# A change to a kernel

A Trainium2 kernel in Tile for eight cores. Each change is traced through the code before it is run; then its result is given, and at the end why.

## The reference

~~~python
import jax, jax.numpy as jnp
from jax import lax
import numpy as np
D_MODEL = 1024
BATCH = 1
SEQ = 1024
DEPTH = 1
MEM_LEN = 256
GLA_HEADS = 4
GLA_DK = 64
GLA_DV = 128
GLA_RANK = 16
GLA_TAU = 16.0
GLA_CHUNK = 64
GLA_QK = GLA_HEADS * GLA_DK
GLA_V = GLA_HEADS * GLA_DV
FOX_HEADS = 4
FOX_HD = 128
FOX_W = FOX_HEADS * FOX_HD
FOX_BLOCK = 128
MEM_HEADS = 4
MEM_HD = 128
MEM_W = MEM_HEADS * MEM_HD
N_BRANCH = 3
BRANCH_W = 512
D_FF = -(-8 * D_MODEL // (3 * 256)) * 256
EPS = 1e-6
IN_SIZES = (GLA_QK, GLA_QK, GLA_V, GLA_V, GLA_RANK,
            FOX_W, FOX_W, FOX_W, FOX_HEADS,
            MEM_W,
            N_BRANCH * D_MODEL)
IN_WIDTH = sum(IN_SIZES)
IN_OFFSETS = tuple(int(o) for o in np.cumsum(IN_SIZES)[:-1])
kernel_name = "hybrid_gla_fox_mem_parallel_trunk"
def _rmsnorm(x, g):
    xf = x.astype(jnp.float32)
    y = xf * lax.rsqrt(jnp.mean(xf * xf, axis=-1, keepdims=True) + EPS)
    return (y * g.astype(jnp.float32)).astype(x.dtype)
def _heads(t, n):
    b, s, w = t.shape
    return t.reshape(b, s, n, w // n).transpose(0, 2, 1, 3)
def _merge(t):
    b, h, s, d = t.shape
    return t.transpose(0, 2, 1, 3).reshape(b, s, h * d)
def _gla(q, k, v, log_a):
    out_dtype = v.dtype
    b, h, s, dk = q.shape
    dv = v.shape[-1]
    c = GLA_CHUNK
    n = s // c
    qc = (q.astype(jnp.float32) * (GLA_DK ** -0.5)).reshape(b, h, n, c, dk)
    kc = k.astype(jnp.float32).reshape(b, h, n, c, dk)
    vc = v.astype(jnp.float32).reshape(b, h, n, c, dv)
    cum = jnp.cumsum(log_a.astype(jnp.float32).reshape(b, h, n, c, dk), axis=-2)
    cum_last = cum[..., -1:, :]
    q_in = qc * jnp.exp(cum)
    k_in = kc * jnp.exp(-cum)
    k_out = kc * jnp.exp(cum_last - cum)
    tril = jnp.tril(jnp.ones((c, c), dtype=bool))
    attn = jnp.where(tril, jnp.einsum('bhncd,bhnsd->bhncs', q_in, k_in), 0.0)
    o_intra = jnp.einsum('bhncs,bhnsv->bhncv', attn, vc)
    chunk_state = jnp.einsum('bhncd,bhncv->bhndv', k_out, vc)
    decay = jnp.exp(cum_last[..., 0, :])
    def step(state, inp):
        d, cs = inp
        return d[..., None] * state + cs, state
    _, s_in = lax.scan(step, jnp.zeros((b, h, dk, dv), jnp.float32),
                       (jnp.moveaxis(decay, 2, 0), jnp.moveaxis(chunk_state, 2, 0)))
    s_in = jnp.moveaxis(s_in, 0, 2)
    o_inter = jnp.einsum('bhncd,bhndv->bhncv', q_in, s_in)
    return (o_intra + o_inter).reshape(b, h, s, dv).astype(out_dtype)
def _fox(q, k, v, log_f):
    b, h, s, hd = q.shape
    nb = s // FOX_BLOCK
    scale = hd ** -0.5
    cum = jnp.cumsum(log_f, axis=-1)
    qb = jnp.moveaxis(q.reshape(b, h, nb, FOX_BLOCK, hd), 2, 0)
    cb = jnp.moveaxis(cum.reshape(b, h, nb, FOX_BLOCK), 2, 0)
    starts = jnp.arange(nb, dtype=jnp.int32) * FOX_BLOCK
    kpos = jnp.arange(s, dtype=jnp.int32)
    def block(args):
        q_i, c_i, i0 = args
        logits = (jnp.einsum('bhqd,bhkd->bhqk', q_i, k).astype(jnp.float32) * scale
                  + c_i[..., None] - cum[:, :, None, :])
        qpos = i0 + jnp.arange(FOX_BLOCK, dtype=jnp.int32)
        mask = kpos[None, :] <= qpos[:, None]
        p = jax.nn.softmax(jnp.where(mask, logits, -jnp.inf), axis=-1)
        return jnp.einsum('bhqk,bhkd->bhqd', p.astype(v.dtype), v)
    out = lax.map(block, (qb, cb, starts))
    return jnp.moveaxis(out, 0, 2).reshape(b, h, s, hd)
def _cross(q, k, v):
    logits = jnp.einsum('bhqd,bhkd->bhqk', q, k).astype(jnp.float32) * (q.shape[-1] ** -0.5)
    p = jax.nn.softmax(logits, axis=-1)
    return jnp.einsum('bhqk,bhkd->bhqd', p.astype(v.dtype), v)
def setup_float32(seed: int = 0) -> dict:
    key = jax.random.key(0)
    ks = jax.random.split(key, 24)
    L, D = DEPTH, D_MODEL
    def nrm(k, shape, scale):
        return jax.random.normal(k, shape, jnp.float32) * scale
    def gain(k, shape):
        return 1.0 + 0.02 * jax.random.normal(k, shape, jnp.float32)
    return {
        "x": nrm(ks[0], (BATCH, SEQ, D), 1.0),
        "mem": nrm(ks[1], (BATCH, MEM_LEN, D), 1.0),
        "g_mix": gain(ks[2], (L, D)),
        "w_in": nrm(ks[3], (L, D, IN_WIDTH), D ** -0.5),
        "w_gla_a2": nrm(ks[4], (L, GLA_RANK, GLA_QK), GLA_RANK ** -0.5),
        "b_gla_a": nrm(ks[5], (L, GLA_QK), 0.1),
        "g_gla_out": gain(ks[6], (L, GLA_V)),
        "b_fox_f": nrm(ks[7], (L, FOX_HEADS), 0.1),
        "g_fox_q": gain(ks[8], (L, FOX_HD)),
        "g_fox_k": gain(ks[9], (L, FOX_HD)),
        "g_mem": gain(ks[10], (L, D)),
        "w_mem_kv": nrm(ks[11], (L, D, 2 * MEM_W), D ** -0.5),
        "g_mem_q": gain(ks[12], (L, MEM_HD)),
        "g_mem_k": gain(ks[13], (L, MEM_HD)),
        "b_gate": nrm(ks[14], (L, N_BRANCH * D), 0.1),
        "w_branch": nrm(ks[15], (L, N_BRANCH, BRANCH_W, D), BRANCH_W ** -0.5),
        "w_out": nrm(ks[16], (L, D, D), D ** -0.5),
        "g_ffn": gain(ks[17], (L, D)),
        "w_ffn_gate": nrm(ks[18], (L, D, D_FF), D ** -0.5),
        "w_ffn_up": nrm(ks[19], (L, D, D_FF), D ** -0.5),
        "w_ffn_down": nrm(ks[20], (L, D_FF, D), D_FF ** -0.5),
    }
def reference_float32(x, mem, g_mix, w_in, w_gla_a2, b_gla_a, g_gla_out, b_fox_f, g_fox_q, g_fox_k,
              g_mem, w_mem_kv, g_mem_q, g_mem_k, b_gate, w_branch, w_out,
              g_ffn, w_ffn_gate, w_ffn_up, w_ffn_down):
    for l in range(DEPTH):
        h = _rmsnorm(x, g_mix[l])
        proj = h @ w_in[l]
        (gq, gk, gv, gg, ga1, fq, fk, fv, ff, mq, bg) = jnp.split(proj, IN_OFFSETS, axis=-1)
        log_a = jax.nn.log_sigmoid((ga1 @ w_gla_a2[l] + b_gla_a[l]).astype(jnp.float32)) / GLA_TAU
        o_gla = _gla(_heads(gq, GLA_HEADS), _heads(gk, GLA_HEADS), _heads(gv, GLA_HEADS),
                     _heads(log_a, GLA_HEADS))
        o_gla = _rmsnorm(o_gla, g_gla_out[l].reshape(GLA_HEADS, 1, GLA_DV))
        y_gla = _merge(o_gla) * jax.nn.silu(gg)
        log_f = jax.nn.log_sigmoid((ff + b_fox_f[l]).astype(jnp.float32)).transpose(0, 2, 1)
        o_fox = _fox(_rmsnorm(_heads(fq, FOX_HEADS), g_fox_q[l]),
                     _rmsnorm(_heads(fk, FOX_HEADS), g_fox_k[l]),
                     _heads(fv, FOX_HEADS), log_f)
        y_fox = _merge(o_fox)
        mkv = _rmsnorm(mem, g_mem[l]) @ w_mem_kv[l]
        mk, mv = jnp.split(mkv, 2, axis=-1)
        o_mem = _cross(_rmsnorm(_heads(mq, MEM_HEADS), g_mem_q[l]),
                       _rmsnorm(_heads(mk, MEM_HEADS), g_mem_k[l]),
                       _heads(mv, MEM_HEADS))
        y_mem = _merge(o_mem)
        gates = jax.nn.sigmoid(bg + b_gate[l])
        merged = None
        for i, y_b in enumerate((y_gla, y_fox, y_mem)):
            term = gates[..., i * D_MODEL:(i + 1) * D_MODEL] * (y_b @ w_branch[l, i])
            merged = term if merged is None else merged + term
        x = x + merged @ w_out[l]
        h2 = _rmsnorm(x, g_ffn[l])
        x = x + (jax.nn.silu(h2 @ w_ffn_gate[l]) * (h2 @ w_ffn_up[l])) @ w_ffn_down[l]
    return x
_drawn_inputs = setup_float32
def setup_float32(seed=0):
    import zlib
    import numpy as np
    out = dict(_drawn_inputs(seed))
    spreads = {}
    factors = {'g_mix': 3.068,
     'b_gla_a': 3.701,
     'g_gla_out': 8.0,
     'b_fox_f': 5.207,
     'g_fox_q': 8.0,
     'g_fox_k': 8.0,
     'g_mem': 8.0,
     'g_mem_q': 8.0,
     'g_mem_k': 8.0,
     'b_gate': 3.035,
     'g_ffn': 11.713}
    for name, (base, spread) in spreads.items():
        noise = np.random.default_rng([zlib.crc32(name.encode()), seed]).standard_normal(out[name].shape)
        drawn = base * np.exp(spread * noise) if base else spread * noise
        out[name] = __import__('jax').numpy.asarray(drawn.astype(out[name].dtype))
    for name, factor in factors.items():
        out[name] = (out[name] * factor).astype(out[name].dtype)
    return out
def setup_inputs():
    return {k: jnp.asarray(v).astype(jnp.bfloat16) for k, v in setup_float32(0).items()}
def reference(**inputs):
    out = reference_float32(**{k: v.astype(jnp.float32) for k, v in inputs.items()})
    return jax.tree.map(lambda v: v.astype(jnp.bfloat16), out)
~~~

## The kernel

This version passes the check below. Parts that the changes do not touch are left out, as marked.

~~~python
from contextlib import ExitStack
import ml_dtypes
import numpy as np
import concourse.bass as bass
from concourse import mybir
from concourse.kernels.custom_comms.operand import get_peer_info
from concourse.libnrt import PhysicalAddress, logical_to_physical_core_id
F32 = mybir.dt.float32
BF = mybir.dt.bfloat16
ACT = mybir.ActivationFunctionType
ALU = mybir.AluOpType
AX = mybir.AxisListType
D = 1024
# ... lines 14 to 38 left out
class Weave:
    LAT = {"PE": 0.2, "DVE": 0.13, "ACT": 0.13}
    def __init__(self, res, busy):
        self.avail = {k: [0.0] * n for k, n in res.items()}
        self.free = dict(busy)
        self.flags = {}
        self.now = 0.0
    def set(self, name, delay=0.0):
        self.flags[name] = self.now + delay
# ... lines 48 to 50 left out
    def _take(self, banks):
        best = None
        for alt in banks:
            at, ok = 0.0, True
            for t in set(alt):
# ... lines 56 to 61 left out
            if ok and (best is None or at < best[0]):
                best = (at, alt)
        return best
    def run(self, chains):
        live = [[prio, gen, 0.0, next(gen), None] for prio, gen in chains]
        while live:
            best = None
            for c in live:
                prio, _, ready, want, last = c
                if isinstance(want, str):
                    if want not in self.flags:
                        continue
                    c[2] = max(ready, self.flags[want])
                    best = (-1.0, prio, c, None)
                    break
                eng, _, banks = want
                at, alt = max(ready - (self.LAT[eng] if eng == last else 0.0), self.free[eng]), None
                if banks:
                    got = self._take(banks)
                    if got is None:
                        continue
                    at, alt = max(at, got[0]), got[1]
                if best is None or (at, prio) < best[:2]:
                    best = (at, prio, c, alt)
            at, _, c, alt = best
            if not isinstance(c[3], str):
                eng, dur, _ = c[3]
                for t in alt or ():
                    self.avail[t].remove(min(self.avail[t]))
                self.free[eng] = at + dur
                c[2] = at + dur + self.LAT[eng]
                c[4] = eng
            else:
                c[4] = None
            self.now = c[2]
            try:
                c[3] = c[1].send(alt)
            except StopIteration:
                live.remove(c)
def kernel(tc, ins, outs):
# ... lines 102 to 130 left out
    with (
        tc.sbuf_pool(name="pp", bufs=1) as pp,
        tc.psum_pool(name="ps", bufs=1) as ps,
    ):
# ... lines 135 to 141 left out
        def warm(n, after):
            t = gp_ps()
            with tc.issue_after(after.ins):
                for _ in range(n):
                    nc.tensor.matmul(t[:], lhsT=idb, rhs=hT2[:, 0, 0, :], start=True, stop=True)
        k32 = pp.tile([128, 516], F32, name="k32")
        kbf = pp.tile([128, 384], BF, name="kbf")
        tri32, sup32, tri64, sup64 = (k32[:, n * 128:(n + 1) * 128] for n in range(4))
        sel2 = k32[:, 512:514]
        idb, mqk, m01 = (kbf[:, n * 128:(n + 1) * 128] for n in range(3))
        ones32 = pp.tile([128, 128], F32, name="ones32")
        nc.gpsimd.memset(ones32[:], 1.0)
        oneb = pp.tile([128, 128], BF, name="oneb")
# ... lines 155 to 160 stand in the diff
            nc.scalar.activation(dst, src, ACT.Ln, bias=epsb[:])
            nc.scalar.activation(dst, dst, ACT.Exp, scale=-0.5)
        def rsqrt_dve(pool, dst, src):
            n = src.shape[1]
            xe = pool.tile([128, n], F32, name="nr_x", tag="nr_x", bufs=2)
            xh = pool.tile([128, n], F32, name="nr_h", tag="nr_h", bufs=2)
            t = pool.tile([128, n], F32, name="nr_t", tag="nr_t", bufs=2)
            I32 = mybir.dt.int32
            nc.vector.tensor_scalar(xe[:], src, EPS, None, ALU.add)
            nc.vector.tensor_scalar(xh[:], src, EPS, -0.5, ALU.add, ALU.mult)
            nc.vector.tensor_scalar(t[:].bitcast(I32), xe[:].bitcast(I32), 1, None, ALU.arith_shift_right)
            nc.vector.tensor_scalar(dst.bitcast(I32), t[:].bitcast(I32), -1.0, float(0x5F3759DF), ALU.mult, ALU.add)
            for _ in range(2):
# ... lines 174 to 187 left out
        hT2 = pp.tile([128, 2, 8, 512], BF, name="hT")
        hT = hT2[:, 0]
        wgu = pp.tile([128, 2, 8, 256], BF, name="wgu")
        wg = pp.tile([128, 8, 384], BF, name="wg")
        wb = pp.tile([128, 12, 128], BF, name="wb")
        vecs = pp.tile([128, 32], F32, name="vecs")
        gqk = pp.tile([128, 2], F32, name="gqk")
        hbg = pp.tile([128, 3], F32, name="hbg")
        ms = pp.tile([128, 10], F32, name="ms")
        rs = pp.tile([128, 10], F32, name="rs")
        xo = pp.tile([128, D], BF, name="xo")
        rsbc = pp.tile([128, 1024], BF, name="rsbc")
        late = ExitStack()
        with tc.sbuf_pool(name="yp", bufs=1, reuse_waits="tile") as yp, \
             tc.sbuf_pool(name="x2", bufs=1, reuse_waits="tile") as x2:
          with tc.sbuf_pool(name="x1", bufs=1, side="right") as xp:
# ... lines 204 to 207 left out
            vrow = yp.tile([32, 128], BF, name="vrow")
# ... lines 209 to 216 left out
            nc.gpsimd.memset(vrow[:], 0.0)
            for (r, nm) in ((8, "g_mem"), (16, "g_ffn")):
                nc.gpsimd.dma_start(vrow[r:r + 8, :], ins[nm][0].rearrange("(k p) -> k p", p=128))
            for (r, nm) in ((27, "g_fox_q"), (28, "g_fox_k"), (29, "g_mem_q"), (30, "g_mem_k"), (31, "g_gla_out")):
                nc.gpsimd.dma_start(vrow[r:r + 1, :], ins[nm][:, :])
# ... lines 222 to 224 left out
            whd = xp.tile([128, 8, 913], BF, name="whd")
            wsrc = w_in.rearrange("(k p) f -> p k f", p=128)
            def load_head(dst, off, n, mul):
                with nc.allow_non_contiguous_dma(reason="one forget-gate column"):
                    wload(whd[:, :, dst:dst + n], wsrc[:, :, bass.ds(h * mul + off, n)])
# ... lines 230 to 233 left out
            wload(k32[:], t32[:])
# ... lines 235 to 240 left out
            nc.scalar.dma_start(
                vrow[24:27, :],
# ... lines 243 to 250 left out
            wkv = xp.tile([128, 8, 256], BF, name="wkv")
            msrc = ins["w_mem_kv"][0].rearrange("(k p) f -> p k f", p=128)
            wload(wkv[:, :, 0:128], msrc[:, :, bass.ds(h * 128, 128)])
            wload(wkv[:, :, 128:256], msrc[:, :, bass.ds(h * 128 + 512, 128)])
# ... lines 255 to 259 left out
            gmix_t = pp.tile([128, 8], F32, name="gmix_t")
            gmix, gmem, gffn = gmix_t[:], vecs[:, 8:16], vecs[:, 16:24]
# ... lines 262 to 280 left out
            dge = yp.tile([128, 6, 128], BF, name="dge")
            def eps_diag(a, b, o):
                t = yp.tile([128, 4], F32, name="epc", tag="epc", bufs=2)
                nc.vector.tensor_scalar(t[:, 0:b - a], ms[:, a:b], EPS, EPS, ALU.add, ALU.mult)
                for n in range(b - a):
                    nc.vector.tensor_scalar(dge[:, o + n, :], idb, t[:, n:n + 1], None, ALU.mult)
# ... lines 287 to 296 left out
            kT_own = bun[:, 0:512]
# ... lines 298 to 302 left out
            lpre = yp.tile([128, 4], F32, name="lpre")
            lsuf = yp.tile([128, 4], F32, name="lsuf")
            nc.gpsimd.memset(lpre[:, 0:1], 0.0)
            nc.gpsimd.memset(lsuf[:, 3:4], 0.0)
            ncj = yp.tile([128, 4], F32, name="ncj")
            cown = yp.tile([128, 4, 3], BF, name="cown")
            qT = yp.tile([128, 2, 512], BF, name="qT")
            mqT = yp.tile([128, 2, 512], BF, name="mqT")
            memT = xp.tile([128, 8, 256], BF, name="memT")
            dg2 = xp.tile([128, 8, 128], BF, name="dg", tag="dg", bufs=1)
            p2 = yp.tile([128, 4, 400], F32, name="p2")
            gvb = yp.tile([128, 4, 144], BF, name="gvb")
            mkT = yp.tile([128, 256], BF, name="mkT")
            mv = yp.tile([128, 2, 128], BF, name="mv")
# ... lines 317 to 323 stand in the diff
            zl = xp.tile([128, 4, 64], F32, name="zl")
            la = xp.tile([128, 4, 64], F32, name="la")
            lav = la[:].rearrange("p t c -> p (t c)")
            dec = yp.tile([64, 8], F32, name="dec")
            e3 = xp.tile([128, 4, 64], F32, name="e3")
            e1 = xp.tile([128, 4, 64], F32, name="e1")
            e2 = xp.tile([128, 4, 64], F32, name="e2")
            qi = yp.tile([128, 4, 64], BF, name="qi")
            ki = yp.tile([128, 4, 64], BF, name="ki")
            ko = yp.tile([128, 2, 4, 64], BF, name="ko")
            S32 = yp.tile([64, 9, 128], F32, name="S32")
            dc = yp.tile([64, 8], F32, name="dc")
            pf = yp.tile([128, 1], F32, name="pf")
            nc.gpsimd.memset(gaT[:], 1.0)
# ... lines 338 to 352 left out
            mP = yp.tile([128, 4, 256], BF, name="mP")
            mPT = yp.tile([128, 2, 4, 128], BF, name="mPT")
            th = x2.tile([128, 4, 128], F32, name="th")
            yg = x2.tile([128, 4, 128], BF, name="yg")
            gts = x2.tile([128, 3, 1024], BF, name="gts")
            ybuf = [x2.tile([128, 8, 512], BF, name=f"ybuf{b}") for b in range(3)]
            PT = x2.tile([128, 8, 512], BF, name="PT", tag="PT", bufs=1)
            mT = pp.tile([128, 1024], BF, name="mT")
            ystack = ExitStack()
            ycc = None
            def send_y(b):
                inc = ycc.remote_dma_broadcast_einops(ybuf[b][:], yT[:, b, :], remote_sem=ycc.sems[b],
                                                      repeat="R p f -> S p R f")
# ... lines 366 to 372 stand in the diff
            V, A, T = nc.vector, nc.scalar, nc.tensor
            last_mm = []
            lns = []
            def ln_done(n=8):
                lns.append(1)
                if len(lns) == n:
                    W.set("ln")
            def c_rows():
                for j in (1, 3):
                    yield "ACT", 1.04, None
                    mean_sq(xt_own[j], j, True)
                    if j == 1:
                        yield "DVE", 1.14, None
                        mean_sq(xt_own[2], 2, False)
                yield "ACT", 0.2, None
                A.activation(rs[:, 0:4], ms[:, 0:4], ACT.Ln, bias=epsb[:])
                ln_done()
                yield "ACT", 0.1, None
                A.activation(rs[:, 0:4], rs[:, 0:4], ACT.Exp, scale=-0.5)
                W.set("rs")
                yield "DVE", 0.07, None
                V.tensor_copy(bun[:, 1036:1040], rs[:, 0:4])
                yield "DVE", 0.72, None
                eps_diag(0, 4, 0)
                W.set("dge")
            def c_vecs():
                yield "vr"
                yield "PE", 0.13, [("sm",)]
                vt = sm_ps([128, 32])
                T.matmul(vt[:], lhsT=vrow[:], rhs=idb[0:32, 0:32], start=True, stop=True)
                yield "DVE", 0.07, None
                V.tensor_copy(vecs[:], vt[:])
                W.rel("sm")
                yield "DVE", 0.3, None
                sc = HD ** -0.5
                V.scalar_tensor_tensor(gqk[:, 0:1], vecs[:, 27:28], sc, vecs[:, 28:29], mul, mul)
                V.scalar_tensor_tensor(gqk[:, 1:2], vecs[:, 29:30], sc, vecs[:, 30:31], mul, mul)
                V.tensor_scalar(hbg[:], vecs[:, 24:27], 0.5, None, mul)
                V.tensor_scalar(pf[:], mvalid[:], NEG / 2, None, ALU.is_gt)
                W.set("vecs")
            def c_proj(w, src, n, o, gain, hi, lo, needs, done):
                for f in needs[:-1]:
                    yield f
                for k in range(8):
                    _ = yield "PE", 0.265 * n / 512, [("mm",)] if k == 0 else None
                    if k == 0:
                        u = mm_ps([128, n])
                    T.matmul(u[:], lhsT=w[:, k, :], rhs=src[:, k, 0:n], start=(k == 0), stop=(k == 7))
                yield "ACT", 0.05 + 0.43 * n / 512, [("rq",)]
                sq = xp.tile([128, 512], BF, name="sq", tag="sq", bufs=2)
                A.activation(sq[:, 0:n], u[:], ACT.Square, scale=HD ** -0.5)
                yield needs[-1]
                yield "PE", 0.53 * n / 512, [("sm",)]
                ss = sm_ps([128, n])
                T.matmul(ss[:], lhsT=oneb[:], rhs=dge[:, o:o + n // 128, :].rearrange("p t c -> p (t c)"),
                         start=True, stop=False)
                T.matmul(ss[:], lhsT=oneb[:], rhs=sq[:, 0:n], start=False, stop=True)
                r = xp.tile([128, 512], F32, name="rq", tag="rq", bufs=2)
                yield "ACT", 0.05 + 0.43 * n / 512, None
                A.activation(r[:, 0:n], ss[:], ACT.Ln)
                W.rel("sm")
                ln_done()
                yield "ACT", 0.05 + 0.47 * n / 512, None
                A.activation(r[:, 0:n], r[:, 0:n], ACT.Exp, scale=-0.5)
                if lo is None:
                    yield "DVE", 0.06 + 0.54 * n / 512, None
                    V.tensor_tensor(hi, u[:], r[:, 0:n], mul)
                    W.rel("mm", "rq")
                else:
                    yield "DVE", 0.67, [("qf",)]
                    f = xp.tile([128, 512], F32, name="qf", tag="qf", bufs=1)
                    V.scalar_tensor_tensor(f[:, 0:n], u[:], gain, r[:, 0:n], mul, mul)
                    W.rel("mm", "rq")
                    yield "ACT", 0.52, None
                    A.copy(hi, f[:, 0:n])
                    yield "DVE", 0.6, None
                    V.tensor_tensor(lo, f[:, 0:n], hi, ALU.subtract)
                    W.rel("qf")
                W.set(done)
            def split3(dst, src):
                t = yp.tile([128, 4], F32, name="sp3", tag="sp3", bufs=2)
                s3 = src.unsqueeze(2)
                V.tensor_copy(dst[:, :, 0:1], s3)
                V.tensor_tensor(t[:].unsqueeze(2), s3, dst[:, :, 0:1], ALU.subtract)
                V.tensor_copy(dst[:, :, 1:2], t[:].unsqueeze(2))
                V.tensor_tensor(dst[:, :, 2:3], t[:].unsqueeze(2), dst[:, :, 1:2], ALU.subtract)
            pas = []
            def c_val():
# ... lines 461 to 465 left out
                W.set("val")
            def c_bundle():
                nonlocal ycc
                yield "fv"
                for jj in range(2):
                    for j in range(2):
# ... lines 472 to 476 left out
                        for k in range(8):
                            T.matmul(pa[:, j, :], lhsT=hT[:, k, r0:r0 + 128], rhs=whd[:, k, 384:513],
                                     start=(k == 0), stop=(k == 7), skip_group_check=True)
                yield "rs"
                W.set("pas")
# ... lines 482 to 485 left out
                A.activation(zlf[:], zf[:], ACT.Abs)
                yield "ACT", 0.1, None
                A.activation(zlf[:], zlf[:], ACT.Exp, scale=-1.0)
                yield "ACT", 0.1, None
                A.activation(zlf[:], zlf[:], ACT.Ln, bias=1.0)
                ln_done()
                yield "DVE", 0.07, None
                V.scalar_tensor_tensor(lf[:], zf[:], 0.0, zlf[:], ALU.min, ALU.subtract)
                for j in range(3):
                    yield "DVE", 0.07, None
                    V.tensor_tensor(lpre[:, j + 1:j + 2], lpre[:, j:j + 1], lf[:, j:j + 1], add)
                    yield "DVE", 0.07, None
                    V.tensor_tensor(lsuf[:, 2 - j:3 - j], lsuf[:, 3 - j:4 - j], lf[:, 3 - j:4 - j], add)
# ... lines 499 to 506 stand in the diff
                yield "fkd"
                yield "val"
                to_partner(1, kvo[:], bun[:], 6000)
                to_partner(0, hT2[:, 1], hT2[:, 0], 4000)
                pstack.close()
                ycc = ystack.enter_context(tc.collective(
                    replica_groups=RG, shared_outs=[t[:] for t in ybuf] + [T_oth[:]], sems=4))
                W.set("kvo", 5.0)
                W.set("hTo", 9.5)
                yield "DVE", 0.07, None
                V.tensor_scalar(ncj[:], cps[:, 0, :], -1.0, None, mul)
                W.rel("sm")
                yield "DVE", 0.5, None
                split3(cown, ncj[:])
                W.set("cown")
            def c_scale():
                yield "rs"
                for hf in range(2):
# ... lines 525 to 534 left out
                    T.matmul(rb[:], lhsT=oneb[:], rhs=dg.rearrange("p t c -> p (t c)"), start=True, stop=True)
# ... lines 536 to 538 left out
                    W.set(f"rb{hf}")
            def c_gproj():
                yield "gl"
                for j in range(4):
                    for k in range(8):
# ... lines 544 to 546 left out
                        T.matmul(pa[:], lhsT=hT[:, k, j * 128:(j + 1) * 128], rhs=whd[:, k, 513:785],
# ... lines 548 to 555 left out
                W.set("gvb")
            def c_ggate():
                yield "gg"
# ... lines 559 to 561 left out
                for j in range(4):
                    if j:
                        yield "PE", 0.55, None
                    for k in range(8):
                        T.matmul(pa[:, j, :], lhsT=hT[:, k, j * 128:(j + 1) * 128], rhs=whd[:, k, 785:913],
# ... lines 567 to 571 left out
                W.set("ggd")
            def c_memrows():
                yield "vecs"
                for j in range(2):
# ... lines 576 to 580 left out
                    dst = memT[:, :, j * 128:(j + 1) * 128]
# ... lines 582 to 588 left out
                W.set("memT")
            def c_memms():
# ... lines 591 to 599 left out
                W.set("rsm")
                yield "DVE", 0.4, None
                eps_diag(8, 10, 4)
                W.set("dgm")
            def c_memv():
                yield "memT"
                yield "wv"
                for j in range(2):
                    yield "PE", 0.55, [("mm",)]
                    pm = mm_ps([128, 128])
                    for k in range(8):
                        T.matmul(pm[:], lhsT=memT[:, k, j * 128:(j + 1) * 128], rhs=wkv[:, k, 128:256],
                                 start=(k == 0), stop=(k == 7))
                    yield "rsm"
                    yield "DVE", 0.2, None
                    V.tensor_scalar(mv[:, j, :], pm[:], rs[:, 8 + j:9 + j], None, mul)
                    W.rel("mm")
                W.set("mv")
            def c_row():
                yield "kvo"
                yield "cown"
                yield "DVE", 0.07, None
                V.tensor_copy(coth[:], kvo[:, 1024:1036].rearrange("p (t c) -> p t c", t=4))
                yield "DVE", 0.13, None
                V.tensor_scalar(coth[:, :, 0:1], coth[:, :, 0:1], mvalid[:], None, add)
                yield "PE", 0.64, [("tp",)]
                tpc = tp_ps([3, 8, 128])
# ... lines 627 to 633 stand in the diff
                yield "gvb"
                yield "vecs"
                yield "PE", 0.3, [("tp",)]
                tpg = tp_ps([16, 512])
                for j in range(4):
                    T.transpose(tpg[:, j * 128:(j + 1) * 128], gvb[:, j, 128:144], idb)
                yield "DVE", 0.33, None
                V.tensor_copy(gaT[0:16, :], tpg[:])
                W.rel("tp")
                yield "PE", 0.25, [("sm",)]
                zps = sm_ps()
                zp = zps[:, 0:256].rearrange("p (t c) -> p t c", t=4)
                for j in range(4):
# ... lines 647 to 678 left out
                W.set("e")
# ... lines 680 to 699 left out
                W.set("S32")
                W.set("T", 5.0)
            def c_gla():
# ... lines 703 to 717 left out
                nc.gpsimd.tensor_tensor(qd[:].rearrange("p j (b r) -> p (j b) r", b=2),
                                qkT[:, 0].rearrange("p j (b r) -> p (j b) r", b=2),
                                dc[:].unsqueeze(2).to_broadcast([64, 8, 64]), mul)
                yield "S32"
                yield "ln"
                yield "PE", 0.37, [("sm",)]
                at = sm_ps([128, 4, 128])
                for j in range(4):
                    T.matmul(at[:, j, :], lhsT=qkT[:, 1, j, :], rhs=qkT[:, 0, j, :], start=True, stop=True)
                yield "DVE", 0.6, None
                V.tensor_tensor(aT[:], at[:], m01.unsqueeze(1).to_broadcast([128, 4, 128]), mul)
                W.rel("sm")
                yield "ACT", 0.95, None
# ... lines 731 to 740 stand in the diff
                yield "T"
                yield "DVE", 0.2, None
                V.tensor_scalar(S0[:], T_oth[:], pf[0:64, :], None, mul)
                yield "PE", 0.35, None
                for j in range(4):
                    T.matmul(po[:, j, :], lhsT=qd[:, j, :], rhs=S0[:], start=False, stop=True, skip_group_check=True)
                for j in range(4):
                    yield "ACT", 0.3, None
                    junk = yp.tile([128, 128], BF, name="junkq", tag="junkq", bufs=2)
                    A.activation(junk[:], po[:, j, :], ACT.Square, scale=HD ** -0.5, accum_out=gss[:, j:j + 1])
                yield "DVE", 1.9, None
                rsqrt_dve(yp, grs[:], gss[:])
                yield "th"
                for j in range(4):
                    yield "DVE", 0.26, None
                    V.scalar_tensor_tensor(yg[:, j, :], po[:, j, :], grs[:, j:j + 1], th[:, j, :], mul, mul)
# ... lines 757 to 762 left out
                V.tensor_scalar(yT[:, 0, :], tp[:], vecs[:, 31:32], 0.5, mul, mul)
                W.rel("tp")
                send_y(0)
                W.set("y0", 5.5)
            def c_silu():
# ... lines 768 to 773 left out
                W.set("th")
            def c_mem():
                yield "mkT"
                yield "mqT"
                for jj in range(2):
                    got = yield "PE", 1.0, [("mm",), ("fx",)]
                    msc = banks[got[0]]([128, 2, 256])
                    for j in range(2):
                        for q in range(2):
                            c0 = (2 * jj + j) * 128
                            T.matmul(msc[:, j, :], lhsT=mqT[:, q, c0:c0 + 128], rhs=mkT[:], start=(q == 0), stop=(q == 1))
# ... lines 785 to 797 left out
                tpp = tp_ps([128, 2, 4, 128])
                for b in range(2):
                    for j in range(4):
                        T.transpose(tpp[:, b, j, :], mP[:, j, b * 128:(b + 1) * 128], idb)
                yield "ACT", 0.9, None
                A.copy(mPT[:], tpp[:])
                W.rel("tp")
                yield "mv"
                yield "PE", 0.55, [("mm",)]
                po = mm_ps()
                for b in range(2):
                    T.matmul(po[:], lhsT=mv[:, b, :], rhs=mPT[:, b].rearrange("p j q -> p (j q)"),
                             start=(b == 0), stop=(b == 1))
                yield "ACT", 0.48, None
# ... lines 812 to 818 stand in the diff
                yield "qT"
                got = yield "PE", 0.85, [("fx", "fx", "st"), ("mm", "mm", "st"), ("fx", "mm", "st")]
# ... lines 821 to 832 stand in the diff
                yield "DVE", 0.6, None
                V.tensor_reduce(st[:, 0:1], spo[:], AX.X, ALU.max, negate=True)
                yield "DVE", 0.06 + 0.134 * (j + 1), None
                V.tensor_reduce(st[:, 1:2], spw[:, 0:w], AX.X, ALU.max, negate=True)
                yield "DVE", 0.07, None
                V.tensor_tensor(st[:, 2:3], st[:, 0:1], st[:, 1:2], ALU.min)
                yield "ACT", 0.66, [("P",)]
                P = x2.tile([128, 1024], BF, name="P", tag="P", bufs=2)
                A.activation(P[:, 0:512], spo[:], ACT.Exp, bias=st[:, 2:3], accum_out=st[:, 3:4])
                yield "ACT", 0.24 + 0.107 * (j + 1), None
                A.activation(P[:, 512:512 + w], spw[:, 0:w], ACT.Exp, bias=st[:, 2:3], accum_out=st[:, 4:5])
                W.rel(*got[:2])
                yield "DVE", 0.07, None
                V.tensor_tensor(st[:, 5:6], st[:, 3:4], st[:, 4:5], add)
# ... lines 847 to 862 left out
                W.set(f"P{j}")
            def c_pv():
# ... lines 865 to 867 left out
                po = mm_ps()
                for t in range(8):
                    q0 = 0 if t < 4 else (t - 4) * 128
                    vv = v_o[:, t, :] if t < 4 else v_own[:, t - 4, :]
                    T.matmul(po[:, q0:512], lhsT=vv, rhs=PT[:, t, q0:512], start=(t == 0), stop=(t == 7),
# ... lines 873 to 875 left out
                A.copy(yT[:, 1, :], po[:])
                W.rel("mm")
                send_y(1)
                W.set("y1", 5.5)
            def c_gates():
                for n, (b, ph) in enumerate((b, ph) for b in (2, 1, 0) for ph in range(2)):
# ... lines 882 to 891 left out
                    W.set(f"gm{n}")
                    evac.append((gp, got))
            evac = []
            def c_gate_out():
                for n, (b, ph) in enumerate((b, ph) for b in (2, 1, 0) for ph in range(2)):
                    half = p_s if ph == 0 else 1 - p_s
                    yield f"gm{n}"
                    yield f"rb{ph}"
                    gp, got = evac[n]
                    yield "DVE", 0.6, [("f2",)]
                    gs = x2.tile([128, 512], F32, name="gs", tag="f2", bufs=2)
                    V.tensor_tensor(gs[:], gp[:], rsbc[:, ph * 512:(ph + 1) * 512], mul)
                    W.rel(*got)
                    yield "ln"
                    yield "ACT", 0.61, None
                    A.activation(gts[:, b, bass.ds(half * 512, 512)], gs[:], ACT.Tanh, bias=hbg[:, b:b + 1], scale=0.5)
                    W.rel("f2")
                    if ph == 1:
# ... lines 910 to 916 stand in the diff
                    for a in range(2):
                        yield "PE", 1.0, [("mm",) if acc is not None else ("mm", "PT")]
                        if acc is None:
                            acc = x2.tile([128, 2, 2, 512], F32, name="acc", tag="PT", bufs=1)
                        bp = mm_ps()
                        for hh in range(4):
                            mm = T.matmul(bp[:], lhsT=wb[:, b * 4 + hh, :], rhs=ybuf[b][:, 2 * hh + a, :],
                                          start=(hh == 0), stop=(hh == 3))
                        last_mm[:] = [mm]
                        gsl = gts[:, b, a * 512:(a + 1) * 512]
                        yield "DVE", 0.6, None
                        V.scalar_tensor_tensor(acc[:, min(n_, 1), a, :], gsl, 1.0, bp[:], add, mul)
                        W.rel("mm")
                        if n_ == 1:
                            yield "DVE", 0.6, None
                            V.tensor_tensor(acc[:, 0, a, :], acc[:, 0, a, :], acc[:, 1, a, :], add)
                        elif n_ == 2:
                            m4, a4 = mT[:].rearrange("p (i a r) -> p i a r", a=2, r=128), acc[:].rearrange(
                                "p b a (i r) -> p b a i r", r=128)
                            (nc.vector if a else nc.gpsimd).tensor_tensor(m4[:, :, a, :], a4[:, 0, a], a4[:, 1, a], add)
            gv = [gvb[:, j, 0:128] for j in range(4)]
            with tc.manual_schedule(engines={mybir.EngineType.PE, mybir.EngineType.DVE, mybir.EngineType.Activation}):
                wt = gp_ps()
                for _ in range(32):
                    nc.tensor.matmul(wt[:, 0:128], lhsT=wsrc0[:], rhs=wsrc0[:], start=True, stop=True)
                mean_sq(xt_own[0], 0, False)
                vt0 = sm_ps([128, 8])
                nc.tensor.matmul(vt0[:], lhsT=vmix[:], rhs=idb[0:8, 0:8], start=True, stop=True)
                nc.vector.tensor_copy(gmix_t[:], vt0[:])
                for j in range(4):
                    gain_T(xt_own[j], hT[:, :, j * 128:(j + 1) * 128], gmix, ("mm", "fx")[j // 2])
                W.run([(-12, c_rows()), (-11, c_proj(whd[:, :, 0:128], hT, 512, 0, None, kT_own, None, ("fk", "dge"), "fkd")),
                       (-10, c_bundle()), (-9.5, c_val()), (-9, c_vecs()), (-8, c_scale()),
                       (-7, c_proj(whd[:, :, 128:256], hT, 512, 0, gqk[:, 0:1], qT[:, 0, :], qT[:, 1, :],
                                   ("fq", "vecs", "dge"), "qT")),
                       (-6, c_gproj()), (5.5, c_ggate()), (0, c_row()), (1, c_state()), (2, c_gla())] +
                      [(3 + j, c_fox(j)) for j in range(4)] +
                      [(-5, c_proj(whd[:, :, 256:384], hT, 512, 0, gqk[:, 1:2], mqT[:, 0, :], mqT[:, 1, :],
                                    ("mq", "vecs", "dge"), "mqT")),
                       (-4.8, c_memms()), (-4.6, c_memrows()),
                       (-4.4, c_proj(wkv[:, :, 0:128], memT, 256, 4, None, mkT[:], None, ("memT", "wk", "dgm"), "mkT")),
                       (-4.2, c_memv()),
                       (7, c_pv()), (2.5, c_mem()), (9, c_merge()), (10, c_silu()), (1.5, c_gate_out()), (12, c_gates())])
          lp = late.enter_context(tc.sbuf_pool(name="lp", bufs=1, side="right", reuse_waits="tile"))
          if True:
            wout = lp.tile([128, 8, 1024], BF, name="wout")
            wd = [lp.tile([128, 8, 1024], BF, name=f"wd{b}") for b in range(2)]
            wd2 = lp.tile([128, 2, 3, 1024], BF, name="wd2")
            wgu2 = lp.tile([128, 2, 8, HR], BF, name="wgu2")
            for k in range(0, 8, 4):
                wload(wout[:, k:k + 4, 0:512], ins["w_out"][0].rearrange("(k p) f -> p k f", p=128)[:, k:k + 4, 0:512])
            for k in range(0, 8, 4):
                wload(wout[:, k:k + 4, 512:1024], ins["w_out"][0].rearrange("(k p) f -> p k f", p=128)[:, k:k + 4, 512:1024])
            for (a, nm) in ((0, "w_ffn_gate"), (1, "w_ffn_up")):
                wload(wgu[:, a], ins[nm][0].rearrange("(k p) f -> p k f", p=128)[:, :, bass.ds(pid * 256, 256)])
            for (a, nm) in ((0, "w_ffn_gate"), (1, "w_ffn_up")):
                for k in range(0, 8, 4):
# ... lines 974 to 986 left out
        with tc.sbuf_pool(name="zp", bufs=1, reuse_waits="tile") as zp_:
            x1 = zp_.tile([128, D], F32, name="x1")
# ... lines 989 to 998 left out
            for c in range(4):
# ... lines 1000 to 1014 left out
                nc.vector.scalar_tensor_tensor(x1[:, cols], op[:], 0.5, xo[:, cols], ALU.mult, ALU.add)
                junk = zp_.tile([128, 256], BF, name="junkx", tag="junkx", bufs=2)
                nc.scalar.activation(junk[:], x1[:, cols], ACT.Square, scale=D ** -0.5, accum_out=ms3[:, c:c + 1])
# ... lines 1018 to 1077 left out
            with tc.manual_schedule(engines={mybir.EngineType.PE}):
# ... lines 1079 to 1081 left out
                nc.tensor.matmul(rp[:, 0:128], lhsT=oneb[:], rhs=dg3[:], start=True, stop=True)
# ... lines 1083 to 1103 left out
            dps_ = [(mm_ps, mm_ps, fx_ps, fx_ps)[n]([128, w]) for n, (_, w) in enumerate(blocks)]
            steps = [[(arec[b][:, r, :], wd[b][:, r, :]) for r in range(8)] for b in range(2)]
            steps.append([((act2[:, 0, j, :], arec2[:, j, :])[o], wd2[:, o, j, :]) for o in range(2) for j in range(3)])
            def down(n, bs):
                c0, w = blocks[n]
                for b in bs:
                    for m, (lhs, rhs) in enumerate(steps[b]):
# ... lines 1111 to 1114 left out
            def emit(n):
                c0, w = blocks[n]
                ob = zp_.tile([128, 384], BF, name="ob", tag="ob", bufs=4)
                nc.vector.tensor_tensor(ob[:, 0:w], dps_[n][:], x1[:, c0:c0 + w], ALU.add)
# ... lines 1119 to 1145 left out
~~~

## The check

Each version is built for the chip and then run in the instruction-level simulator with its race detector on. The run must end, and the outputs must be finite and agree with the reference within bounds. A version can fail by a data race, a semaphore race, a deadlock, NaN or inf, wrong values, a read of memory that it has not written, or a refusal by the build. The simulator fills memory that was never written with NaN and refuses most reads of bytes that still belong to an earlier tile. Tile gives a tile its slot at its first write; tiles of one tag take their slots in the order in which the code first writes them, while other ready work may be reordered; a deadlock over slots is found when the kernel is built. The race detector takes semaphore waits and drains, with what follows from them, as order. Queue order serves between TensorE's matmuls and transposes, except in the row-tile case below; on another engine it does not order a compute instruction's write after an earlier compute instruction's read, whatever the distance. It also counts as data races, when nothing orders them, two engines on one PSUM bank and 32-partition quadrant, reads included; two matmuls from different row tiles of one tiling mode into one bank and quadrant; and two Pool instructions in which different Q7 cores both read or both write the same 16 partitions, the cores being counted from each operand's start partition. A wait on an engine's compute instruction covers its earlier compute instructions. Most reads of SBUF or PSUM bytes last written under another tensor's name are refused, padding included.

## Change 1, to the kernel above

~~~diff
--- before.py
+++ after.py
@@ -155,6 +155,8 @@
         nc.gpsimd.memset(oneb[:], 1.0)
         epsb = pp.tile([128, 1], F32, name="epsb")
         nc.gpsimd.memset(epsb[:], EPS)
+        zb = pp.tile([128, 128], BF, name="zb")
+        nc.gpsimd.memset(zb[:], 0.0)
         wsrc0 = pp.tile([128, 128], BF, name="wsrc0")
         nc.vector.memset(wsrc0[:], 1.0)
         def rsqrt_act(dst, src):
@@ -317,7 +319,8 @@
             kT_o = kvo[:, 0:512]
             v_o = kvo[:, 512:1024].rearrange("p (t c) -> p t c", t=4)
             coth = yp.tile([128, 4, 3], BF, name="coth")
-            crow = yp.tile([3, 8, 128], BF, name="crow")
+            crow = yp.tile([128, 8, 128], BF, name="crow")
+            nc.gpsimd.memset(crow[:], 0.0)
             cr = crow[:].rearrange("p t c -> p (t c)")
             z = xp.tile([128, 4, 64], F32, name="z")
             gaT = xp.tile([32, 512], BF, name="gaT")
@@ -366,7 +369,7 @@
                 ycc.wait_inc(ycc.sems[b], inc, acquire=[ybuf[b][:]])
             W = Weave({"tp": 2, "mm": 2, "fx": 2, "sm": 1, "gp": 1, "P": 2, "st": 4, "f2": 2, "PT": 0, "rq": 2, "qf": 1},
                       {"PE": 0.9, "ACT": 0.8, "DVE": 0.8})
-            W.flags.update(vr=6.5, fk=1.0, fv=2.9, fq=4.4, k32=5.2, gl=9.0, mq=10.5, gg=11.9, x0=12.7, x1=13.5, wk=15.3, wv=16.7,
+            W.flags.update(vr=7.5, fk=1.0, fv=2.9, fq=4.4, k32=5.2, gl=9.0, mq=10.5, gg=11.9, x0=12.7, x1=13.5, wk=15.3, wv=16.7,
                            wg2=18.2, wg1=20.3, wg0=21.7, wb=27.1)
             banks = {"mm": mm_ps, "fx": fx_ps, "gp": gp_ps, "sm": sm_ps}
             mul, add = ALU.mult, ALU.add
@@ -499,8 +502,9 @@
                 yield "k32"
                 yield "PE", 0.55, [("sm",)]
                 cps = sm_ps([128, 2, 4])
-                for (a, tri, col) in ((1, sup32, lsuf), (0, tri32, lpre)):
+                for (a, tri) in ((1, sup32), (0, tri32)):
                     T.matmul(cps[:, a, :], lhsT=tri, rhs=lf[:], start=True, stop=False, skip_group_check=True)
+                for (a, col) in ((1, lsuf), (0, lpre)):
                     T.matmul(cps[:, a, :], lhsT=ones32[:], rhs=col[:], start=False, stop=True, skip_group_check=True)
                 yield "DVE", 0.5, None
                 split3(sfx, cps[:, 1, :])
@@ -627,7 +631,7 @@
                 for t in range(8):
                     T.transpose(tpc[:, t, :], (coth if t < 4 else cown)[:, t % 4, :], idb)
                 yield "DVE", 0.6, None
-                V.tensor_copy(crow[:], tpc[:])
+                V.tensor_copy(crow[0:3], tpc[:])
                 W.rel("tp")
                 W.set("crow")
             def c_state():
@@ -731,10 +735,11 @@
                 A.copy(Sb[:], S32[:, 0:8, :])
                 yield "PE", 1.7, [("sm",)]
                 po = sm_ps([128, 4, 128])
-                T.matmul(po[:].rearrange("p j c -> p (j c)"), lhsT=vrow[0:1, :], rhs=hT[0:1, 0, :], start=True, stop=False,
+                T.matmul(po[:].rearrange("p j c -> p (j c)"), lhsT=zb[:], rhs=hT[:, 0, :], start=True, stop=False,
                          skip_group_check=True)
                 for j in range(4):
                     T.matmul(po[:, j, :], lhsT=aT[:, j, :], rhs=gv[j], start=False, stop=False, skip_group_check=True)
+                for j in range(4):
                     for b in range(2):
                         T.matmul(po[b * 64:(b + 1) * 64, j, :], lhsT=qkT[:, 0, j, b * 64:(b + 1) * 64],
                                  rhs=Sb[:, 2 * j + b, :], start=False, stop=False, skip_group_check=True)
@@ -812,7 +817,7 @@
                 A.copy(yT[:, 2, :], po[:])
                 W.rel("mm")
                 send_y(2)
-                W.set("y2", 14.0)
+                W.set("y2", 8.0)
             def c_fox(j):
                 w = (j + 1) * 128
                 yield "crow"
@@ -821,12 +826,12 @@
                 spo, spw = banks[got[0]](), banks[got[1]]()
                 for q in range(2):
                     T.matmul(spo[:], lhsT=qT[:, q, j * 128:(j + 1) * 128], rhs=kT_o, start=(q == 0), stop=False)
-                T.matmul(spo[:], lhsT=oneb[0:3, :], rhs=cr[:, 0:512], start=False, stop=True)
+                T.matmul(spo[:], lhsT=oneb[:], rhs=cr[:, 0:512], start=False, stop=True)
                 yield "PE", 0.1 + 0.2 * (j + 1), None
                 for q in range(2):
                     T.matmul(spw[:, 0:w], lhsT=qT[:, q, j * 128:(j + 1) * 128], rhs=kT_own[:, 0:w],
                              start=(q == 0), stop=False, skip_group_check=True)
-                T.matmul(spw[:, 0:w], lhsT=oneb[0:3, :], rhs=cr[:, 512:512 + w], start=False, stop=False,
+                T.matmul(spw[:, 0:w], lhsT=oneb[:], rhs=cr[:, 512:512 + w], start=False, stop=False,
                          skip_group_check=True)
                 T.matmul(spw[:, w - 128:w], lhsT=idb, rhs=mqk, start=False, stop=True, skip_group_check=True)
                 st = yp.tile([128, 6], F32, name="st", tag="st", bufs=4)
@@ -910,7 +915,7 @@
                         W.set(f"g{b}")
             def c_merge():
                 acc = None
-                for n_, b in enumerate((2, 1, 0)):
+                for n_, b in enumerate((2, 0, 1)):
                     yield f"y{b}"
                     yield f"g{b}"
                     yield "wb"
~~~

### Trace

1. Hunks in order.
 - H1: new tile `zb` [128,128] BF in `pp` (256 bytes a partition), zeroed by a Pool memset.
 - H2: `crow` grows from 3 to 128 partitions, still 2048 bytes a partition, and gains a Pool memset. `cr` now spans 128 partitions.
 - H3: Weave flag `vr` goes from 6.5 to 7.5.
 - H4: in `c_bundle` the four matmuls into `cps` (bank `sm`) are reordered: both `tri` matmuls first, then both `ones32` matmuls.
 - H5: the copy out of `tpc` goes to `crow[0:3]`.
 - H6: the zeroing matmul of `po` (bank `sm`) takes `zb` and all rows of `hT[:, 0, :]`, and the `j` loop is split in two.
 - H7: `y2` delay goes from 14.0 to 8.0.
 - H8: `lhsT=oneb[:]` in place of `oneb[0:3, :]`, twice.
 - H9: merge order goes from (2,1,0) to (2,0,1).

2. H1 and the first half of H6. Who writes `zb` before it is read? `nc.gpsimd.memset(zb[:], 0.0)` covers all 128x128 elements, SBUF only, which Pool may write, and Tile orders the later PE read behind it. The other operand, `hT[:, 0, :]`, is [128,512]. It is filled by `gain_T(xt_own[j], hT[:, :, j * 128:(j + 1) * 128], ...)` for j = 0..3, so columns 0..511 of every row are finite. Zero times finite gives 0 in all 512 columns of `po`, and `start=True` there clears then sets the bits of the whole bank once. Shapes: K=128, M=128, N=512 fp32, one bank. This closes on the memset line.

3. H2, H5, H8. Does the wider contraction change the sum, or read unwritten bytes? The memset covers partitions 0..127 of `crow`, and `V.tensor_copy(crow[0:3], tpc[:])` then overwrites rows 0..2 from `tpc` [3,8,128], all eight `t` having been transposed. The two writers are on different engines over the same bytes, and Tile tracks write after write. If the memset were to come second, rows 0..2 would be lost, but it is traced first, near the tile's creation. With `oneb` all ones, rows 3..127 add 1 x 0 = 0 to each column, so `spo` and `spw` get the same three-term sum. lhsT and rhs both start at partition 0. Nothing else printed reads `crow`. No fault.

4. H3 and H7. These are numbers for the Weave model. `vr` postpones `c_vecs`; chains that need `vecs` wait on the flag `W.set("vecs")`, which is set only after its instructions are written. `y2` is set after `send_y(2)`. An earlier time can move merge matmuls forward in the PE queue, where they may stall, but the broadcast they wait on is already written ahead of them. The real order for `ybuf[2]` comes from `ycc.wait_inc(... acquire=[ybuf[b][:]])`. Timing only.

5. H9. Does anything in the loop depend on b beyond indexing? Trip n_=0, b=2: acquires `PT`, writes `acc[:, 0, a]`. Trip n_=1, b=0: writes `acc[:, 1, a]`, then adds it into slot 0. Trip n_=2, b=1: writes `acc[:, 1, a]` again and forms `mT` from slots 0 and 1. `wb[:, b * 4 + hh]`, `ybuf[b]` and `gts[:, b]` follow b. The waits `y0`, `g0` come before `y1`, `g1`. `c_gate_out` still runs (2,1,0) and is not held by the merge, which keeps no `mm` between its trips. `y0` comes from `c_gla`, which the printed lines do not make wait on the merge. The three-term sum is only reassociated. Clean.

6. H6, second half. Old order per j: `aT` matmul, then two `qkT` matmuls. New order: four `aT` matmuls, then eight. All carry `start=False`, so no bits are cleared after the first full-bank matmul, and each addition lands on a set bit. The `qkT` matmuls have K=64 from partition 0 and outputs at partitions 0 or 64, so their row position is the same and only the column position differs. Addition commutes up to rounding. Neighbouring TensorE writes go in queue order. Closed by `start=False` on every one of the twelve.

7. H4. `cps = sm_ps([128, 2, 4])` is 8 fp32 columns, 32 bytes, so slots a=0 (columns 0..3) and a=1 (columns 4..7) share one 2 KiB bank and all four quadrants. Question: does the second `start=True` disturb the first group? Per the Trainium skill's PSUM page, a first matmul of a group clears the written bits of the whole bank in the quadrants it writes, not just its own columns; data stay. Old order:
 - `sup32`, start: columns 4..7 = S, bits set.
 - `ones32` x `lsuf`: bits set, so it adds, giving S + L.
 - `tri32`, start: clears all bits, writes columns 0..3. Columns 4..7 are finished and keep their data.
 - `ones32` x `lpre`: adds.

8. New order, by hand:
 - a=1 `sup32`, `start=True`: columns 4..7 = S, bits set.
 - a=0 `tri32`, `start=True`: clears the bank's bits, including columns 4..7; columns 0..3 = T, bits set there only.
 - a=1 `ones32` x `lsuf`, `start=False`: bits of columns 4..7 are clear, so it overwrites. They hold L only, and S is lost.
 - a=0 `ones32` x `lpre`, `start=False`: bits set, giving T + P, right.
 
 The same page states that two groups open at once in one bank and quadrant lose the first partial sum in just this way, with no error. `skip_group_check=True` stands on all four, so that group check is asked not to object. Nothing is left unwritten, so no NaN fill is read.

9. How far does the loss travel? `split3(sfx, cps[:, 1, :])` turns columns 4..7 into the suffix term. `kvo[:, 1024:1036]` becomes `coth`, and `to_partner(1, kvo[:], bun[:], 6000)` sends `bun`; the definition of `sfx` is left out, but its shape and this path fit columns 1024..1035 of `bun`. Without S every key within a 128-key tile of the other half gets one common bias instead of its own running forget sum. With `lf` a log sigmoid of values a few units wide, the missing amount reaches some hundred in the logits over a tile, which shifts the softmax of queries in the second half. The values stay finite, since the row maximum is subtracted before `Exp`. In particular, queries soon after position 512 give weight to keys that should have decayed. That is far outside rounding.

10. Weighing. H1, H2, H3, H5 to H9 trace clean; no unordered access, illegal operand or cyclic wait appears in them. H4 loses the `sup32` term on every core and every schedule, silently. The forecast is a run that ends with finite outputs that disagree with the reference.

Verdict before the run: it gives wrong values (chance of passing: 3 in 100).

### Result

The version gave wrong values.

~~~text
AssertionError: relative error 5.474354e-02 > 2e-2
assert 0.054743538944037225 < 0.02
~~~

## Trying a fix

Steps 7 and 8 found this fault: in `cps`, the `start=True` of `tri32` clears the bits of columns 4..7 before `ones32` x `lsuf`, so the `sup32` sums are lost. The relative error 5.474354e-02 against the bound 2e-2 is that loss reaching the outputs through `sfx`, as step 9 follows.

~~~diff
--- before.py
+++ after.py
@@ -504,5 +504,5 @@
                 cps = sm_ps([128, 2, 4])
                 for (a, tri) in ((1, sup32), (0, tri32)):
-                    T.matmul(cps[:, a, :], lhsT=tri, rhs=lf[:], start=True, stop=False, skip_group_check=True)
+                    T.matmul(cps[:, a, :], lhsT=tri, rhs=lf[:], start=(a == 1), stop=False, skip_group_check=True)
                 for (a, col) in ((1, lsuf), (0, lpre)):
                     T.matmul(cps[:, a, :], lhsT=ones32[:], rhs=col[:], start=False, stop=True, skip_group_check=True)
~~~

Only `sup32`, the first matmul into the bank, now clears the bits. `tri32` finds columns 0..3 clear and overwrites them; both `ones32` matmuls then find set bits and add. All four outputs cover the same 128 partitions, and the batched order stays. The remaining risk is a second fault hidden by the wrong values, in the wider `crow`, the `zb` matmul or the merge order; the run did end with finite values, so that risk is small. Chance of passing: 93 in 100.

The patched version passed the check.

The run confirms that, with the first `start=True` alone, every output agrees within bounds; the patched version was not run on a chip. The patch cures the fault: `sup32` alone clears the bits, and it is issued first. It adds no wait and gives up no part of the change, the batched order included. A separate PSUM bank for each `a` would also keep the bits apart, but it would have to come from elsewhere, since `W` counts one `sm`. The other hunks passed only together, none tested alone.

## Why change 1 failed

The rule is the Trainium skill's PSUM page: a first matmul clears the written bits of its whole bank in the quadrants it writes, not the data, and a later matmul without that flag overwrites where the bit is clear. Before the change, the suffix group was complete when `tri32` cleared its bits, so nothing was added to it afterwards. A chip would be harmed too: the page gives this loss as measured on trn2, with no error raised.

The trace in hindsight. The trace's forecast was right, by the right cause: step 8 decided it, with step 7 showing why the old order was safe. Step 9 rested on a left-out line for `sfx`, and its "some hundred in the logits over a tile" is an estimate that the message neither confirms nor refutes. Step 5's "is not held by the merge" rests partly on left-out lines. The patched version keeps all of H1 to H9 but the second `start=True` of H4, so its pass bears out, for the check, that the other hunks do no harm together.

To carry over. When matmuls that share a PSUM bank and quadrant are reordered, replay the written bits in issue order: a second `start=True` before the first group's last matmul makes that group's next matmul overwrite instead of add.
